# A change to a kernel

A Trainium2 kernel in raw Bass. Each change is traced through the code before it is run; then its result is given, and at the end why.

## The inputs

From the reference program:

~~~python
D_MODEL = 1024
BATCH = 1
SEQ = 1024
DEPTH = 1
DEC_BATCH = 1
DEC_SEQ = 32
PAST_LEN = 2048
CHUNK = 64
HEAD_DIM = 64
N_SB_HEADS = 8
N_SWA_HEADS = 8
N_SWA_KV_HEADS = 2
SWA_GROUP = N_SWA_HEADS // N_SWA_KV_HEADS
WINDOW = 128
N_BAND = WINDOW // CHUNK + 1
SB_BLOCK = 128
SB_WIDTH = N_SB_HEADS * HEAD_DIM
SWA_WIDTH = N_SWA_HEADS * HEAD_DIM
SWA_KV_WIDTH = N_SWA_KV_HEADS * HEAD_DIM
MIX_WIDTH = SB_WIDTH + SWA_WIDTH
IN_WIDTH = 3 * SB_WIDTH + SWA_WIDTH + 2 * SWA_KV_WIDTH
SPLITS = (SB_WIDTH, 2 * SB_WIDTH, 3 * SB_WIDTH, 3 * SB_WIDTH + SWA_WIDTH,
          3 * SB_WIDTH + SWA_WIDTH + SWA_KV_WIDTH)
N_KEYS = 128
N_EXPERTS = N_KEYS * N_KEYS
N_PEER_HEADS = 8
PEER_QUERY_DIM = 256
PEER_HALF = PEER_QUERY_DIM // 2
PEER_TOPK = 16
PEER_BLOCK = 128
RMS_EPS = 1e-6
kernel_name = 'stickbreak_swa_peer_streaming_step'
_drawn_inputs = setup_inputs
def setup_inputs(seed: int = 0) -> dict:
    key = jax.random.key(seed)
    ks = jax.random.split(key, 20)
    def nrm(k, shape, scale):
        return jax.random.normal(k, shape, jnp.float32) * scale
    return {
        'x_prompt': nrm(ks[0], (BATCH, SEQ, D_MODEL), 1.0),
        'x_sample': nrm(ks[1], (DEC_BATCH, DEC_SEQ, D_MODEL), 1.0),
        'cache_sb_k': nrm(ks[2], (DEPTH, DEC_BATCH, PAST_LEN, N_SB_HEADS, HEAD_DIM), 1.0),
        'cache_sb_v': nrm(ks[3], (DEPTH, DEC_BATCH, PAST_LEN, N_SB_HEADS, HEAD_DIM), 1.0),
        'cache_swa_k': nrm(ks[4], (DEPTH, DEC_BATCH, WINDOW, N_SWA_KV_HEADS, HEAD_DIM), 1.0),
        'cache_swa_v': nrm(ks[5], (DEPTH, DEC_BATCH, WINDOW, N_SWA_KV_HEADS, HEAD_DIM), 1.0),
        'norm_mix': 1.0 + nrm(ks[6], (DEPTH, D_MODEL), 0.1),
        'w_in': nrm(ks[7], (DEPTH, D_MODEL, IN_WIDTH), D_MODEL ** -0.5),
        'swa_sinks': nrm(ks[8], (DEPTH, N_SWA_HEADS), 1.0),
        'norm_sb_out': 1.0 + nrm(ks[9], (DEPTH, SB_WIDTH), 0.1),
        'norm_swa_out': 1.0 + nrm(ks[10], (DEPTH, SWA_WIDTH), 0.1),
        'w_out': nrm(ks[11], (DEPTH, MIX_WIDTH, D_MODEL), MIX_WIDTH ** -0.5),
        'norm_ffn': 1.0 + nrm(ks[12], (DEPTH, D_MODEL), 0.1),
        'w_peer_q': nrm(ks[13], (DEPTH, D_MODEL, N_PEER_HEADS * PEER_QUERY_DIM), D_MODEL ** -0.5),
        'peer_keys_1': nrm(ks[14], (DEPTH, N_KEYS, PEER_HALF), PEER_HALF ** -0.5),
        'peer_keys_2': nrm(ks[15], (DEPTH, N_KEYS, PEER_HALF), PEER_HALF ** -0.5),
        'peer_u': nrm(ks[16], (DEPTH, N_EXPERTS, D_MODEL), D_MODEL ** -0.5),
        'peer_v': nrm(ks[17], (DEPTH, N_EXPERTS, D_MODEL), 0.5),
        'norm_final': 1.0 + nrm(ks[18], (D_MODEL,), 0.1),
    }
def setup_inputs(seed=0):
    import zlib
    import numpy as np
    out = dict(_drawn_inputs(seed))
    spreads = {}
    factors = {}
    for name, (base, spread) in spreads.items():
        noise = np.random.default_rng([zlib.crc32(name.encode()), seed]).standard_normal(out[name].shape)
        drawn = base * np.exp(spread * noise) if base else spread * noise
        out[name] = __import__('jax').numpy.asarray(drawn.astype(out[name].dtype))
    for name, factor in factors.items():
        out[name] = (out[name] * factor).astype(out[name].dtype)
    return out
~~~

## The kernel

This version passes the check below. Parts that the changes do not touch are left out, as marked.

~~~python
from contextlib import ExitStack
import numpy as np
import concourse.bass as bass
from concourse import mybir
ALU = mybir.AluOpType
ACT = mybir.ActivationFunctionType
AXX = mybir.AxisListType.X
F32 = mybir.dt.float32
U32 = mybir.dt.uint32
P = 128
DM = 1024
DK = DM // P
SEQ = 1024
NT = SEQ // P
TS = 32
TOK = SEQ + TS
# ... lines 17 to 26 left out
PH = 8
TOPK = 16
NKEY = 128
QH = 128
EPS = 1e-6
SCALE = HD ** -0.5
MASKED = -1e30
LOWEST = -3.0e38
PAIR_ROWS = [(a, TOPK // (a + 1)) for a in range(TOPK)]
NCAND = sum(n for _, n in PAIR_ROWS)
RING = 8
# ... lines 38 to 43 stand in the diff
    before = (s[:, None] < s[None, :]).astype(np.float32)
    c = {
        "ident": np.eye(P, dtype=np.float32),
        "neg_suffix": -suffix,
        "neg_ones": -np.ones((P, P), np.float32),
        "visible": before,
        "hidden": np.tile((1 - before) * np.float32(MASKED), (1, 4)).astype(np.float32),
        "rank_iota": np.tile(np.arange(NCAND, dtype=np.float32), (P, 1)),
# ... lines 52 to 58 left out
    first = np.where((k >= 0)[None, None, :], bias, MASKED)
# ... lines 60 to 62 left out
    c["fold"] = np.tile(np.eye(TS, dtype=np.float32), (P // TS, 1))
    c["alibi_sample"] = (-slopes[None, :, None] * dist[:, None, :]).astype(np.float32).reshape(TS, -1)
    return c
def rsqrt_guess(nc, act, mean, work, out):
    nc.scalar.activation(work, mean, ACT.Ln)
    act.drain()
    return nc.scalar.activation(out, work, ACT.Exp, scale=-0.5)
def rsqrt_newton(nc, dve, mean, guess, work, out):
    nc.vector.tensor_tensor(work, guess, guess, ALU.mult)
    dve.drain()
    nc.vector.tensor_tensor(work, work, mean, ALU.mult)
    dve.drain()
    nc.vector.tensor_scalar(work, work, -0.5, 1.5, ALU.mult, ALU.add)
    dve.drain()
    return nc.vector.tensor_tensor(out, work, guess, ALU.mult)
def hold(engine, sem, value):
    engine.wait_ge(sem, value)
    engine.nop(nofuse=True)
# ... lines 81 to 84 left out
def projection_phase(nc, io):
    with ExitStack() as ctx:
        sb = lambda name, shape: ctx.enter_context(nc.sbuf_tensor(name, shape, F32))
        ps = lambda name, shape: ctx.enter_context(nc.psum_tensor(name, shape, F32))
        sem = lambda name: ctx.enter_context(nc.semaphore(name))
        ident = sb("p1_ident", [P, P])
        g_mix = sb("g_mix", [P, DK])
        x_in = sb("x_in", [P, 4, DM])
        squares = sb("squares", [P, 2, DM])
        stat = sb("p1_stat", [P, 4, 6])
        xnT = sb("xnT", [P, DK, TOK])
        w = sb("w_cols", [P, 2, DK, P])
        stage = sb("stage", [P, 2, TOK])
# ... lines 98 to 100 left out
        s_const = sem("p1_const")
        s_x = [sem(f"x_loaded{s}") for s in range(4)]
        s_sq = sem("squares_summed")
        s_mean = sem("mean_ready")
        s_guess = sem("guess_ready")
        s_xs = sem("x_scaled")
        s_xT = sem("x_turned")
        s_xnT = sem("xnT_free")
        s_w = [sem(f"w_loaded{s}") for s in range(2)]
        s_mm = sem("projected")
        s_evA = sem("stage_by_act")
        s_evD = sem("stage_by_dve")
        s_st = [sem(f"stage_stored{s}") for s in range(2)]
        s_tr = sem("natural_turned")
        s_nat = sem("natural_ready")
        s_ns = [sem(f"natural_stored{s}") for s in range(2)]
        block = ctx.enter_context(nc.Block())
        def tiles(engine, step, later=None):
            with engine.Fori(0, NT // 4) as four:
                for s in range(4):
                    step(four * 4 + s, s, four, P)
                    if later and s > 0:
                        later(four * 4 + (s - 1), s - 1, P)
                if later:
                    later(four * 4 + 3, 3, P)
            step(NT, 0, NT // 4, TS)
            if later:
                later(NT, 0, TS)
# ... lines 129 to 141 left out
        def _(sp):
            sp.dma_start(ident[:], io["ident"]).then_inc(s_const, 16)
            sp.dma_start(g_mix[:], io["norm_mix"].rearrange("o (k p) -> p (o k)", p=P),
                         allow_slow_non_contiguous=True).then_inc(s_const, 16)
            for t in range(NT + 1):
# ... lines 147 to 149 left out
                sp.dma_start(x_in[0:rows, t % 4, :], src).then_inc(s_x[t % 4], 16)
# ... lines 151 to 155 left out
            with sp.Fori(0, C_END // 2 - 1) as pair:
                for s in range(2):
                    sp.wait_ge(s_mm, pair * 2 + (s + 1))
                    load_w(pair * 2 + (s + 2), s)
        @block.scalar
        def _(act):
            act.preload_act_table_set("natural_log_exp_and_others")
            def square(t, s, turn, rows):
                act.wait_ge(s_x[s], (turn + 1) * 16)
                nc.scalar.activation(squares[0:rows, s % 2, :], x_in[0:rows, s, :], ACT.Square,
                                     accum_out=stat[0:rows, s, 0:1]).then_inc(s_sq, 1)
                act.wait_ge(s_mean, t + 1)
                rsqrt_guess(nc, act, stat[0:rows, s, 1:2], stat[0:rows, s, 2:3],
                            stat[0:rows, s, 3:4]).then_inc(s_guess, 1)
            tiles(act, square)
            act.sem_inc(s_evA, 2)
            def evacuate(c, s, pair, kv, lo):
                act.wait_ge(s_mm, c + 1)
                act.wait_ge(s_st[s], pair * 16)
                act.wait_ge(s_tr, {C_QSB: 2, C_QSW: 10, C_KVSW: 10}[lo] if kv is None or lo == C_KVSW else kv + 1)
                scale = SCALE if kv is None else 1.0
                nc.scalar.activation(stage[:, s, 0:512], acc[s][:, 0:512], ACT.Copy, scale=scale)
                nc.scalar.activation(stage[:, s, SEQ:TOK], acc[s][:, 1024:1024 + TS], ACT.Copy,
                                     scale=scale).then_inc(s_evA, 1)
# ... lines 180 to 255 left out
            def store(c, s, pair, kv, lo):
                pool.wait_ge(s_evA, c + 3)
                pool.wait_ge(s_evD, c + 3)
                pool.dma_start(io["projT"][c, :, :], stage[:, s, :]).then_inc(s_st[s], 16)
# ... lines 260 to 271 left out
def attention_phase(nc, io):
    with ExitStack() as ctx:
        sb = lambda name, shape: ctx.enter_context(nc.sbuf_tensor("at_" + name, shape, F32))
        ps = lambda name, shape: ctx.enter_context(nc.psum_tensor("at_" + name, shape, F32))
        sem = lambda name: ctx.enter_context(nc.semaphore(name))
        ident = sb("ident", [P, P])
# ... lines 278 to 290 left out
        soft = sb("soft", [P, DM])
# ... lines 292 to 308 left out
        stat = sb("tail_stat", [P, 6, 2])
# ... lines 310 to 327 left out
        S = {n: sem("a_" + n) for n in names}
        block = ctx.enter_context(nc.Block())
        def tiles(engine, step):
            for t in range(3):
                step(t, t)
            with engine.Fori(3, NT) as t:
                step(t, 3)
# ... lines 335 to 369 left out
            def tile(t, past):
                hold(sync, S["z"], sync.snap(n) + 1)
                for half in range(2):
                    rows = slice(half * HD, (half + 1) * HD)
                    src = io["projT"][0:4, rows, bass.ds(t * P, P)].rearrange("c p t -> p c t")
                    sync.dma_start(q_pad[rows, :, half, :], src).then_inc(S["q"], 16)
                hold(sync, S["q"], (t + 1) * 32)
                key_block(sync, t, t, n, load_k)
                if not past:
                    load_later_constants()
                if past:
                    key_block(sync, t, t - 1, n, load_k)
                if past > 1:
                    key_block(sync, t, t - 2, n, load_k)
                older_blocks(sync, t, past, n, load_k)
# ... lines 385 to 580 left out
            def tile(t, past):
                if past:
                    key_block(act, t, t, n, diagonal_beside_tail)
                    key_block(act, t, t - 1, n, previous_beside_window)
                else:
                    key_block(act, t, t, n, pair)
                    window(t * 2, 0, P, 2 * P)
                if past > 1:
                    key_block(act, t, t - 2, n, second_beside_window)
                    older_blocks(act, t, past, n, pair)
                else:
                    window(t * 2 + 1, 1, P, 2 * P)
# ... lines 593 to 720 left out
            def tile(t, past):
                if past:
                    dve.wait_ge(S["bias"], 16)
                    key_block(dve, t, t, n, diagonal_beside_tail)
                    key_block(dve, t, t - 1, n, previous_beside_window)
                else:
                    key_block(dve, t, t, n, diagonal)
                    dve.wait_ge(S["late_const"], 6 * 16)
                    window(t * 2, 0, P, 2 * P, bias(0))
                if past > 1:
                    key_block(dve, t, t - 2, n, second_beside_window)
                    older_blocks(dve, t, past, n, earlier)
                else:
                    window(t * 2 + 1, 1, P, 2 * P, bias(1))
# ... lines 735 to 764 left out
        def _(pe):
            pe.wait_ge(S["const"], 5 * 16)
            n = counter(pe)
            def scores(n):
                pe.wait_ge(S["k"], n * 16 + 16)
                for m in range(4):
                    last = nc.tensor.matmul(z[:, bass.ds((n % 2) * 1024 + m * 256, 256)], kT[:, m, :],
                                            q_pad[:, m, :, :].rearrange("p a q -> p (a q)"),
                                            start=(m % 2 == 0), stop=False, skip_group_check=True)
                last.then_inc(S["z"], 1)
# ... lines 775 to 876 left out
            for name in ("z", "tri", "pv"):
                pe.sem_inc(S[name], 1)
# ... lines 879 to 918 left out
            with pe.Fori(1, 5) as g:
# ... lines 920 to 934 left out
                for b in range(4):
                    out = z[:, b * 256:(b + 1) * 256]
                    nc.tensor.matmul(out, neg_suffix[:], sp[:, b * 256:(b + 1) * 256], start=False, stop=False,
                                     skip_group_check=True)
                    for b2 in range(b + 1, 4):
                        nc.tensor.matmul(out, neg_ones[:], sp[:, b2 * 256:(b2 + 1) * 256], start=False, stop=False,
                                         skip_group_check=True)
                    last = nc.tensor.matmul(out, neg_ones[:], later[:, 0:256], start=False, stop=True,
                                            skip_group_check=True)
# ... lines 944 to 946 left out
                for b in range(4):
                    for hd in range(NH):
                        last = nc.tensor.matmul(o_sb[0:TS, hd * HD:(hd + 1) * HD],
                                                probs[:, b * 256 + hd * TS:b * 256 + (hd + 1) * TS],
                                                cache_v[:, b, hd * HD:(hd + 1) * HD], start=False, stop=False,
                                                skip_group_check=True)
# ... lines 953 to 961 left out
def expert_phase(nc, io):
    with ExitStack() as ctx:
        def sb(name, shape, dt=F32):
            return ctx.enter_context(nc.sbuf_tensor("ex_" + name, shape, dt))
        ps = lambda name, shape: ctx.enter_context(nc.psum_tensor("ex_" + name, shape, F32))
        sem = lambda name: ctx.enter_context(nc.semaphore("e_" + name))
        ident = sb("ident", [P, P])
        fold = sb("fold", [P, TS])
        iota = sb("iota", [P, NCAND])
        g_final = sb("g_final", [P, DM])
# ... lines 972 to 979 stand in the diff
        val = sb("val", [P, 2, TOPK])
        ind = sb("ind", [P, 2, TOPK], U32)
        indf = sb("indf", [P, 2, TOPK])
        row = sb("row", [P, TOPK])
        cand = sb("cand", [P, 2, NCAND])
        cand_cut = sb("cand_cut", [P, NCAND])
        best = sb("best", [P, TOPK])
# ... lines 987 to 1212 stand in the diff
                        n = PAIR_ROWS[r][1]
                        nc.vector.tensor_scalar(o[:, at:at + n], b[:, 0:n], a[:, r:r + 1], None, ALU.add)
                        at += n
                    nc.vector.tensor_tensor(o[:, at:at + 6].rearrange("p (r n) -> p r n", r=3),
                                            a[:, 5:8].unsqueeze(2).broadcast_to([P, 3, 2]),
                                            b[:, 0:2].unsqueeze(1).broadcast_to([P, 3, 2]), ALU.add)
# ... lines 1219 to 1226 stand in the diff
                nc.vector.tensor_tensor(pick[:], iota[:].unsqueeze(1).broadcast_to(full),
# ... lines 1228 to 1339 stand in the diff
    "sb_k_prompt": (1, 1, SEQ, NH, HD), "sb_v_prompt": (1, 1, SEQ, NH, HD),
    "swa_k_prompt": (1, 1, WIN, 2, HD), "swa_v_prompt": (1, 1, WIN, 2, HD),
    "sb_k_sample": (1, 1, TS, NH, HD), "sb_v_sample": (1, 1, TS, NH, HD),
    "swa_k_sample": (1, 1, WIN, 2, HD), "swa_v_sample": (1, 1, WIN, 2, HD),
}
SCRATCH = {
    "projT": (C_END, P, TOK),
    "nat": (TOK, NATW),
    "h": (TOK, DM),
    "xn2": (TOK, DM),
    "xn2T": (NT + 1, P, DK * P),
}
INPUT_SHAPES = {
    "x_prompt": (SEQ, DM), "x_sample": (TS, DM), "cache_sb_k": (PAST, SBW), "cache_sb_v": (PAST, SBW),
# ... lines 1354 to 1363 stand in the diff
    import concourse.bacc as _bacc
    from concourse.bass_utils import run_bass_kernel_spmd as _run
    nc = _bacc.Bacc("TRN2", target_bir_lowering=False, num_devices=1)
    arrays = lay_out(inputs)
    io = {n: nc.dram_tensor(n, a.shape, F32, kind="ExternalInput").ap() for n, a in arrays.items()}
    for n, shape in OUTPUTS.items():
        io[n] = nc.dram_tensor(f"out_{n}", shape, F32, kind="ExternalOutput").ap()
    for n, shape in SCRATCH.items():
        io[n] = nc.dram_tensor(f"scratch_{n}", shape, F32, kind="Internal").ap()
# ... lines 1373 to 1376 left out
~~~

## The check

Each version is built for the chip and then run in the instruction-level simulator with its race detector on. The run must end, and the outputs must be finite and agree with the reference within bounds. A version can fail by a data race, a semaphore race, a deadlock, NaN or inf, wrong values, a read of memory that it has not written, or a refusal by the build. The simulator fills memory that was never written with NaN and refuses most reads of bytes that still belong to an earlier tile. The race detector takes semaphore waits and drains, with what follows from them, as order. Queue order serves between TensorE's matmuls and transposes, except in the row-tile case below; on another engine it does not order a compute instruction's write after an earlier compute instruction's read, whatever the distance. It also counts as data races, when nothing orders them, two engines on one PSUM bank and 32-partition quadrant, reads included; two matmuls from different row tiles of one tiling mode into one bank and quadrant; and two Pool instructions in which different Q7 cores both read or both write the same 16 partitions, the cores being counted from each operand's start partition. A wait on an engine's compute instruction covers its earlier compute instructions. Most reads of SBUF or PSUM bytes last written under another tensor's name are refused, padding included.

## Change 1, to the kernel above

~~~diff
--- before.py
+++ after.py
@@ -38,6 +38,14 @@
 SLOTS = PH * TOPK
 COPIES = P // TS
 PART = TOPK // COPIES
+GROUPS = P // TS
+BATCH = 4
+UNITS = NT * PH + 2
+TILE_TICKS = PH * 4
+ROUTES = (NT + 1) * PH
+ROUTE_LEAD = 12
+def route_start(m):
+    return 7 * m // 2 - ROUTE_LEAD
 def constants():
     s = np.arange(P)
     suffix = (s[:, None] >= s[None, :]).astype(np.float32)
@@ -972,8 +980,7 @@
         w_q = sb("w_q", [P, DK, PH * 2 * QH])
         keys = sb("keys", [P, 2, QH])
         keysT = sb("keysT", [P, 2, NKEY])
-        xT_first = sb("xT_first", [P, DK, P])
-        xT = sb("xT", [P, DK, P])
+        xT = sb("xT", [P, 2, DK, P])
         q = sb("q", [P, 2 * QH])
         qT = sb("qT", [P, 2, P])
         cut = sb("cut", [P, 2, NKEY])
@@ -987,226 +994,178 @@
         pos = sb("pos", [P, TOPK], U32)
         posf = sb("posf", [P, TOPK])
         pick = sb("pick", [P, TOPK, NCAND])
-        idxf = sb("idxf", [P, TOPK])
         gate = sb("gate", [P, TOPK])
         soft = sb("soft", [P, 3])
-        idx_all = sb("idx_all", [P, (NT + 1) * SLOTS], U32)
-        gate_all = sb("gate_all", [P, (NT + 1) * SLOTS])
-        idx = sb("idx", [P, 2, TOPK], U32)
-        idx_sample = sb("idx_sample", [P, 2, TOPK], U32)
-        u_row = sb("u_row", [P, RING, DM])
-        v_row = sb("v_row", [P, RING, DM])
-        hid = sb("hid", [P, 2, TOPK])
-        act_hid = sb("act_hid", [P, 2, TOPK])
-        weight = sb("weight", [P, 2, TOPK])
-        diag = sb("diag", [P, 2, TOPK, P])
-        x_tok = sb("x_tok", [P, DM])
+        packed = sb("packed", [P, TOPK, 2])
+        idx = sb("idx", [P, UNITS, TOPK], U32)
+        gates = sb("gates", [P, UNITS, TOPK])
+        uv = sb("uv", [P, RING, 2 * DM])
+        hid = sb("hid", [P, 4, BATCH])
+        act_hid = sb("act_hid", [P, 4, BATCH])
+        gate_fold = sb("gate_fold", [P, 2, TOPK, TS])
+        diag = sb("diag", [P, 4, BATCH, TS])
+        x_rep = sb("x_rep", [P, 2, GROUPS, DM])
         h = sb("h", [P, DM])
-        y = sb("y", [P, DM])
         y_out = sb("y_out", [P, DM])
         stat = sb("stat", [P, 6])
         y_acc = ps("y_acc", [P, DM])
-        x_ps = ps("x_ps", [P, DM])
         q_ps = ps("q_ps", [P, 512])
         qT_ps = ps("qT_ps", [P, 512])
-        s_ps = ps("s_ps", [P, 1024])
-        names = """idx shared xT_first w_q_first w_q const keys_turn keys_copied xT q qe qt qTe scores best gate_exp routed
-                   dot gelu weight diag vmm x_in x_ps h_in y_zero y squares mean guess y_out y_stored""".split()
+        s_ps = ps("s_ps", [P, 512])
+        sel_ps = ps("sel_ps", [P, 512])
+        names = """const keys_turn keys_copied w_q_first w_q xT q qe qt qTe scores cut best gate_exp packed sel routed
+                   gate_fold dot diag vmm h_in y squares mean guess y_out y_stored""".split()
         S = {n: sem(n) for n in names}
-        S_U = [sem(f"u_row{i}") for i in range(RING)]
-        S_V = [sem(f"v_row{i}") for i in range(RING)]
-        DOT0 = RING
-        VMM0 = RING + TOPK
+        S_UV = [sem(f"uv_row{i}") for i in range(RING)]
+        S_X = [sem(f"x_rep{i}") for i in range(2)]
         block = ctx.enter_context(nc.Block())
-        def tiles(engine, tile):
-            tile(0, P)
-            with engine.Fori(1, NT) as t:
-                tile(t, P)
-            tile(NT, TS)
-        def units(engine, t, rows, unit):
-            if rows == TS:
-                for e in range(2):
-                    unit(t * PH + e, e, [], e == 0)
-            elif isinstance(t, int):
-                def both(head):
-                    return [(2 * head + 1, head + 1, xT_first, head + 1, 0), (2 * head + 2, head + PH, xT, head, 1)]
-                with engine.Fori(0, PH // 2 - 1) as pair:
-                    for e in range(2):
-                        unit(pair * 2 + e, e, both(pair * 2 + e), False)
-                unit(PH - 2, 0, both(PH - 2), False)
-                unit(PH - 1, 1, [(2 * PH - 1, 2 * PH - 1, xT, PH - 1, 0)], False)
-            else:
-                def two(pair, opens):
-                    for e in range(2):
-                        head = pair * 2 + e
-                        unit(t * PH + head, e, [(t * PH + head + PH, t * PH + head + PH, xT, head, 0)],
-                             opens and e == 0)
-                two(0, True)
-                with engine.Fori(1, PH // 2) as pair:
-                    two(pair, False)
-        def share(table, e, c):
-            per_head = table[c * TS:(c + 1) * TS, NT * SLOTS:].rearrange("p (h k) -> p h k", h=PH)
-            return per_head[:, 4 * e:4 * e + 4, c * PART:(c + 1) * PART]
-        def shared(table, e, c):
-            return table[c * TS:(c + 1) * TS, e, :].rearrange("p (h k) -> p h k", h=4)
+        def route_at(tick, stage):
+            m = (2 * (tick - stage + ROUTE_LEAD) + 6) // 7
+            return m if 0 <= m < ROUTES and route_start(m) + stage == tick else None
+        def finish_at(tick, stage):
+            t, r = divmod(tick - stage - TILE_TICKS, TILE_TICKS)
+            if tick - stage == UNITS * 4:
+                return NT
+            return t if r == 0 and 0 <= t < NT else None
+        def rows_of(t):
+            return P if t < NT else TS
+        def groups_of(u):
+            return range(BATCH) if u < NT * PH else [0] * BATCH
         @block.sync
         def _(sync):
             for dst, src in ((ident[:], io["ident"]), (fold[:], io["fold"]), (iota[:], io["rank_iota"]),
                              (g_final[:], io["norm_final"].partition_broadcast(P)),
                              (keys[:, 0, :], io["peer_keys_1"]), (keys[:, 1, :], io["peer_keys_2"])):
                 sync.dma_start(dst, src).then_inc(S["const"], 16)
-            for cols in (slice(0, 2 * QH), slice(2 * QH, 2 * PH * QH)):
-                sync.dma_start(w_q[:, :, cols], io["w_peer_q"].rearrange("(k p) n -> p k n", p=P)[:, :, cols]
-                               ).then_inc(S["w_q" if cols.start else "w_q_first"], 16)
-                if cols.start == 0:
-                    sync.dma_start(xT_first[:].rearrange("p k t -> p (k t)"), io["xn2T"][0, :, :]
-                                   ).then_inc(S["xT_first"], 16)
             def load_xT(t):
-                if not (isinstance(t, int) and t == 1):
-                    hold(sync, S["q"], t * PH)
-                sync.dma_start(xT[:].rearrange("p k t -> p (k t)"), io["xn2T"][t, :, :]).then_inc(S["xT"], 16)
-            def load_x(t, rows, tokens):
-                hold(sync, S["x_ps"], t)
-                for first in range(0, P, rows):
-                    sync.dma_start(x_tok[first:first + rows, :], io["xn2"][tokens, :]).then_inc(S["x_in"], 16)
-            def load_h(t, rows, tokens):
-                if not isinstance(t, int) or t > 0:
+                if t >= 2:
+                    hold(sync, S["q"], (t - 1) * PH)
+                sync.dma_start(xT[:, t % 2, :, :].rearrange("p k t -> p (k t)"), io["xn2T"][t, :, :]
+                               ).then_inc(S["xT"], 16)
+            def load_x(t):
+                if t >= 2:
+                    hold(sync, S["dot"], (t - 1) * TILE_TICKS * BATCH)
+                for c in range(COPIES):
+                    rows = slice(c * TS, (c + 1) * TS)
+                    if t < NT:
+                        sync.dma_start(x_rep[rows, t % 2, :, :], io["xn2"][t * P:(t + 1) * P, :].rearrange(
+                            "(j i) d -> i j d", i=TS)).then_inc(S_X[t % 2], 16)
+                    else:
+                        sync.dma_start(x_rep[rows, t % 2, 0, :], io["xn2"][SEQ:TOK, :]).then_inc(S_X[t % 2], 16)
+            def load_h(t):
+                if t:
                     hold(sync, S["y_stored"], t * 16)
-                sync.dma_start(h[0:rows, :], io["h"][tokens, :]).then_inc(S["h_in"], 16)
-            def store(t, rows, dst):
+                sync.dma_start(h[0:rows_of(t), :], io["h"][t * P:t * P + rows_of(t), :]).then_inc(S["h_in"], 16)
+            def store(t):
                 hold(sync, S["y_out"], t + 1)
-                sync.dma_start(dst, y_out[0:rows, :]).then_inc(S["y_stored"], 16)
-            prompt = io["y_prompt"].rearrange("a t d -> (a t) d")
-            load_x(0, P, slice(0, P))
+                dst = io["y_prompt"][0, t * P:(t + 1) * P, :] if t < NT else io["y_sample"][0, :, :]
+                sync.dma_start(dst, y_out[0:rows_of(t), :]).then_inc(S["y_stored"], 16)
+            w_q_rows = io["w_peer_q"].rearrange("(k p) n -> p k n", p=P)
+            sync.dma_start(w_q[:, :, 0:2 * QH], w_q_rows[:, :, 0:2 * QH]).then_inc(S["w_q_first"], 16)
+            load_xT(0)
+            sync.dma_start(w_q[:, :, 2 * QH:], w_q_rows[:, :, 2 * QH:]).then_inc(S["w_q"], 16)
             load_xT(1)
-            load_h(0, P, slice(0, P))
-            with sync.Fori(1, NT) as t:
-                load_x(t, P, bass.ds(t * P, P))
-                load_xT(t + 1)
-                store(t - 1, P, prompt[bass.ds(t * P - P, P), :])
-                load_h(t, P, bass.ds(t * P, P))
-            load_x(NT, TS, slice(SEQ, TOK))
-            store(NT - 1, P, prompt[SEQ - P:SEQ, :])
-            load_h(NT, TS, slice(SEQ, TOK))
-            store(NT, TS, io["y_sample"].rearrange("a t d -> (a t) d"))
+            load_x(0)
+            load_x(1)
+            load_h(0)
+            for t in range(1, NT + 1):
+                if t < NT:
+                    load_xT(t + 1)
+                store(t - 1)
+                load_h(t)
+                if t < NT:
+                    load_x(t + 1)
+            store(NT)
             sync.wait_ge(S["y_stored"], (NT + 1) * 16)
         @block.gpsimd
         def _(pool):
-            def experts(u, e, routed):
-                hold(pool, S["routed"], routed)
-                nc.gpsimd.tensor_copy(idx[:, e, :], idx_all[:, bass.ds(u * TOPK, TOPK)]).then_inc(S["idx"], 1)
-                hold(pool, S["idx"], u + 1)
-            def gather_u(u, rows_of, e, k):
-                hold(pool, S["dot"], u * TOPK + (k + 1 + DOT0 - RING))
-                pool.indirect_dma_start(u_row[:, k % RING, :], None, io["peer_u"],
-                                        bass.IndirectOffsetOnAxis(ap=rows_of[:, e, k:k + 1], axis=0),
-                                        ).then_inc(S_U[k % RING], 16)
-            def gather_v(u, rows_of, e, k):
-                hold(pool, S["vmm"], u * TOPK + (k + 1 + VMM0 - RING))
-                pool.indirect_dma_start(v_row[:, k % RING, :], None, io["peer_v"],
-                                        bass.IndirectOffsetOnAxis(ap=rows_of[:, e, k:k + 1], axis=0),
-                                        ).then_inc(S_V[k % RING], 16)
-            def unit(u, e, table, next_table, next_routed):
-                for k in range(RING, TOPK):
-                    gather_u(u, table, e, k)
-                for k in range(RING):
-                    gather_v(u, table, e, k)
-                if next_table is idx:
-                    experts(u + 1, 1 - e, next_routed)
-                elif next_table is idx_sample:
-                    hold(pool, S["shared"], 1)
-                for k in range(RING, TOPK):
-                    gather_v(u, table, e, k)
-                    if next_table is not None:
-                        gather_u(u + 1, next_table, 1 - e, k - RING)
-            experts(0, 0, 2)
-            for k in range(RING):
-                gather_u(0, idx, 0, k)
-            with pool.Fori(0, PH // 2) as pair:
-                for e in range(2):
-                    unit(pair * 2 + e, e, idx, idx, 2 * (pair * 2 + e + 1) + 1)
-            with pool.Fori(PH // 2, NT * PH // 2 - 1) as pair:
-                for e in range(2):
-                    unit(pair * 2 + e, e, idx, idx, pair * 2 + e + 3)
-            unit(NT * PH - 2, 0, idx, idx, NT * PH + 1)
-            unit(NT * PH - 1, 1, idx, idx_sample, None)
-            unit(NT * PH, 0, idx_sample, idx_sample, None)
-            unit(NT * PH + 1, 1, idx_sample, None, None)
+            for u in range(UNITS):
+                hold(pool, S["routed"], u + 1 if u < NT * PH else NT * PH + 4 * (u - NT * PH + 1))
+                for s in range(TOPK):
+                    g = u * TOPK + s
+                    if g >= RING:
+                        hold(pool, S["vmm"], g - RING + 1)
+                    pool.indirect_dma_start(uv[:, g % RING, :], None, io["peer_uv"],
+                                            bass.IndirectOffsetOnAxis(ap=idx[:, u, s:s + 1], axis=0),
+                                            ).then_inc(S_UV[g % RING], 16)
         @block.scalar
         def _(act):
-            def route_queries(m):
+            act.wait_ge(S["keys_turn"], 1)
+            nc.scalar.activation(keysT[:].rearrange("p f n -> p (f n)"), qT_ps[:, 0:2 * NKEY],
+                                 ACT.Copy).then_inc(S["keys_copied"], 1)
+            def batch(tick):
+                u, ring = tick // 4, tick % 4
+                act.wait_ge(S["dot"], (tick + 1) * BATCH)
+                nc.scalar.activation(act_hid[:, ring, :], hid[:, ring, :], ACT.Gelu)
+                act.wait_ge(S["gate_fold"], u + 1)
+                act.drain()
+                for i in range(BATCH):
+                    made = nc.scalar.activation(diag[:, ring, i, :], gate_fold[:, u % 2, ring * BATCH + i, :], ACT.Copy,
+                                                scale=act_hid[:, ring, i:i + 1])
+                made.then_inc(S["diag"], 1)
+            def copy_q(m):
                 act.wait_ge(S["q"], m + 1)
                 nc.scalar.activation(q[:], q_ps[:, 0:2 * QH], ACT.Copy).then_inc(S["qe"], 1)
+            def copy_qT(m):
                 act.wait_ge(S["qt"], m + 1)
                 nc.scalar.activation(qT[:].rearrange("p f t -> p (f t)"), qT_ps[:, 0:2 * P],
                                      ACT.Copy).then_inc(S["qTe"], 1)
-            def route_gates(m):
+            def exp_gate(m):
                 act.wait_ge(S["best"], m + 1)
                 nc.scalar.activation(gate[:], best[:], ACT.Exp, bias=soft[:, 0:1],
                                      accum_out=soft[:, 1:2]).then_inc(S["gate_exp"], 1)
-            act.sem_inc(S["qe"], 1)
-            act.wait_ge(S["keys_turn"], 1)
-            nc.scalar.activation(keysT[:].rearrange("p f n -> p (f n)"), qT_ps[:, 0:2 * NKEY],
-                                 ACT.Copy).then_inc(S["keys_copied"], 1)
-            route_queries(0)
-            route_gates(0)
-            def finish(t, rows):
+            def square(t):
                 act.wait_ge(S["y"], t + 1)
-                nc.scalar.activation(y_out[0:rows, :], y[0:rows, :], ACT.Square,
-                                     accum_out=stat[0:rows, 0:1]).then_inc(S["squares"], 1)
+                nc.scalar.activation(y_out[0:rows_of(t), :], h[0:rows_of(t), :], ACT.Square,
+                                     accum_out=stat[0:rows_of(t), 0:1]).then_inc(S["squares"], 1)
+            def guess(t):
+                rows = rows_of(t)
                 act.wait_ge(S["mean"], t + 1)
                 rsqrt_guess(nc, act, stat[0:rows, 1:2], stat[0:rows, 2:3], stat[0:rows, 3:4]).then_inc(S["guess"], 1)
-            def tile(t, rows):
-                act.wait_ge(S["x_in"], t * 16 + (16 if rows == P else 16 * COPIES))
-                act.wait_ge(S["dot"], t * SLOTS + DOT0)
-                nc.scalar.activation(x_ps[:], x_tok[:], ACT.Copy).then_inc(S["x_ps"], 1)
-                def unit(u, e, routes, opens):
-                    for r, *_ in routes:
-                        route_queries(r)
-                    if opens:
-                        finish(t - 1, P)
-                    act.wait_ge(S["dot"], u * TOPK + (TOPK + DOT0))
-                    nc.scalar.activation(act_hid[:, e, :], hid[:, e, :], ACT.Gelu).then_inc(S["gelu"], 1)
-                    act.wait_ge(S["vmm"], u * TOPK + (VMM0 - TOPK))
-                    act.wait_ge(S["weight"], u + 1)
-                    for k in range(TOPK):
-                        made = nc.scalar.activation(diag[:, e, k, 0:rows], (ident if rows == P else fold)[:], ACT.Copy,
-                                                    scale=weight[:, e, k:k + 1])
-                        if k % 4 == 3:
-                            made.then_inc(S["diag"], 1)
-                    for r, *_ in routes:
-                        route_gates(r)
-                units(act, t, rows, unit)
-            tiles(act, tile)
-            finish(NT, TS)
+            for tick in range(-ROUTE_LEAD, UNITS * 4 + 3):
+                if 0 <= tick < UNITS * 4:
+                    batch(tick)
+                for stage, step in ((5, exp_gate), (1, copy_qT), (0, copy_q)):
+                    if (m := route_at(tick, stage)) is not None:
+                        step(m)
+                for stage, step in ((1, guess), (0, square)):
+                    if (t := finish_at(tick, stage)) is not None:
+                        step(t)
         @block.vector
         def _(dve):
-            dve.sem_inc(S["dot"], DOT0)
-            dve.sem_inc(S["routed"], 1)
             dve.wait_ge(S["const"], 6 * 16)
-            def top16(values, rest, out, where):
-                for v, o in zip(values, out):
-                    nc.vector.max(o[:, 0:8], v)
-                dve.drain()
-                for v, r, o, w in zip(values, rest, out, where):
-                    nc.vector.max_index(w[:, 0:8], o[:, 0:8], v)
-                    nc.vector.match_replace(r, o[:, 0:8], v, LOWEST)
-                dve.drain()
-                for r, o in zip(rest, out):
-                    nc.vector.max(o[:, 8:16], r)
-                dve.drain()
-                for r, o, w in zip(rest, out, where):
-                    nc.vector.max_index(w[:, 8:16], o[:, 8:16], r)
-                dve.drain()
-            def route(m, u, bank):
-                hold(dve, S["scores"], m + 1)
-                scores = s_ps[:, bank * 512:bank * 512 + 2 * NKEY]
-                top16([scores[:, f * NKEY:(f + 1) * NKEY] for f in range(2)], [cut[:, f, :] for f in range(2)],
-                      [val[:, f, :] for f in range(2)], [ind[:, f, :] for f in range(2)])
+            def batch(tick):
+                u, ring = tick // 4, tick % 4
+                t = u // PH if u < NT * PH else NT
+                if tick % TILE_TICKS == 0:
+                    dve.wait_ge(S_X[t % 2], (t // 2 + 1) * 16 * COPIES)
+                for i, j in enumerate(groups_of(u)):
+                    g = tick * BATCH + i
+                    dve.wait_ge(S_UV[g % RING], (g // RING + 1) * 16)
+                    row_u = uv[:, g % RING, 0:DM]
+                    nc.vector.tensor_tensor_reduce(row_u, row_u, x_rep[:, t % 2, j, :], 1.0, 0.0, ALU.mult, ALU.add,
+                                                   hid[:, ring, i:i + 1]).then_inc(S["dot"], 1)
+            def first_eight(m):
+                dve.wait_ge(S["scores"], m + 1)
+                for f in range(2):
+                    nc.vector.max(val[:, f, 0:8], s_ps[:, f * NKEY:(f + 1) * NKEY])
+                dve.drain()
+                for f in range(2):
+                    scores = s_ps[:, f * NKEY:(f + 1) * NKEY]
+                    nc.vector.max_index(ind[:, f, 0:8], val[:, f, 0:8], scores)
+                    last = nc.vector.match_replace(cut[:, f, :], val[:, f, 0:8], scores, LOWEST)
+                last.then_inc(S["cut"], 1)
+            def second_eight(m):
+                for f in range(2):
+                    nc.vector.max(val[:, f, 8:16], cut[:, f, :])
+                dve.drain()
+                for f in range(2):
+                    nc.vector.max_index(ind[:, f, 8:16], val[:, f, 8:16], cut[:, f, :])
+                dve.drain()
                 nc.vector.tensor_copy(indf[:], ind[:])
                 dve.drain()
                 nc.vector.tensor_scalar(row[:], indf[:, 0, :], float(NKEY), None, ALU.mult)
-                dve.drain()
+            def candidates(m):
                 for o, a, b in ((cand[:, 0, :], val[:, 0, :], val[:, 1, :]), (cand[:, 1, :], row, indf[:, 1, :])):
                     at = 0
                     for r in range(5):
@@ -1219,8 +1178,16 @@
                     nc.vector.tensor_scalar(o[:, at + 6:at + 14], a[:, 8:16], b[:, 0:1], None, ALU.add)
                     assert at + 14 == NCAND
                 dve.drain()
-                top16([cand[:, 0, :]], [cand_cut[:]], [best], [pos])
-                nc.vector.tensor_scalar(soft[:, 0:1], best[:, 0:1], -1.0, None, ALU.mult).then_inc(S["best"], 1)
+                nc.vector.max(best[:, 0:8], cand[:, 0, :])
+                dve.drain()
+                nc.vector.max_index(pos[:, 0:8], best[:, 0:8], cand[:, 0, :])
+                nc.vector.match_replace(cand_cut[:], best[:, 0:8], cand[:, 0, :], LOWEST)
+                dve.drain()
+                nc.vector.max(best[:, 8:16], cand_cut[:])
+                nc.vector.tensor_scalar(soft[:, 0:1], best[:, 0:1], -1.0, None, ALU.mult)
+                dve.drain()
+                nc.vector.max_index(pos[:, 8:16], best[:, 8:16], cand_cut[:]).then_inc(S["best"], 1)
+            def pack(m):
                 nc.vector.tensor_copy(posf[:], pos[:])
                 dve.drain()
                 full = [P, TOPK, NCAND]
@@ -1228,112 +1195,125 @@
                                         posf[:].unsqueeze(2).broadcast_to(full), ALU.is_equal)
                 dve.drain()
                 nc.vector.tensor_tensor(pick[:], pick[:], cand[:, 1, :].unsqueeze(1).broadcast_to(full), ALU.mult)
-                dve.drain()
-                nc.vector.tensor_reduce(idxf[:], pick[:], AXX, ALU.add)
-                dve.drain()
-                nc.vector.tensor_copy(idx_all[:, bass.ds(u * TOPK, TOPK)], idxf[:])
                 dve.wait_ge(S["gate_exp"], m + 1)
                 nc.vector.reciprocal(soft[:, 2:3], soft[:, 1:2])
                 dve.drain()
-                nc.vector.tensor_scalar(gate_all[:, bass.ds(u * TOPK, TOPK)], gate[:], soft[:, 2:3], None,
-                                        ALU.mult).then_inc(S["routed"], 1)
-            route(0, 0, 0)
-            def finish(t, rows):
+                dve.wait_ge(S["sel"], m)
+                nc.vector.tensor_reduce(packed[:, :, 0], pick[:], AXX, ALU.add)
+                nc.vector.tensor_scalar(packed[:, :, 1], gate[:], soft[:, 2:3], None, ALU.mult).then_inc(S["packed"], 1)
+            def spread(m):
+                dve.wait_ge(S["sel"], m + 1)
+                if m < NT * PH:
+                    of = sel_ps[:, 0:32].rearrange("p (j q two) -> p q j two", j=GROUPS, q=BATCH)
+                    to = lambda table: table[:, m, :].rearrange("p (q j) -> p q j", q=BATCH)
+                    nc.vector.tensor_copy(to(idx), of[:, :, :, 0])
+                    nc.vector.tensor_copy(to(gates), of[:, :, :, 1]).then_inc(S["routed"], 1)
+                else:
+                    e, hh = divmod(m - NT * PH, 4)
+                    of = sel_ps[:, 0:8].rearrange("p (q two) -> p q two", q=BATCH)
+                    to = lambda table: table[:, NT * PH + e, hh * BATCH:(hh + 1) * BATCH]
+                    nc.vector.tensor_copy(to(idx), of[:, :, 0])
+                    nc.vector.tensor_copy(to(gates), of[:, :, 1]).then_inc(S["routed"], 1)
+            def fold_gates(u):
+                if u >= 2:
+                    dve.wait_ge(S["diag"], (u - 1) * 4)
+                dve.drain()
+                full = [P, TOPK, TS]
+                nc.vector.tensor_tensor(gate_fold[:, u % 2, :, :], fold[:].unsqueeze(1).broadcast_to(full),
+                                        gates[:, u, :].unsqueeze(2).broadcast_to(full), ALU.mult
+                                        ).then_inc(S["gate_fold"], 1)
+            def add_h(t):
+                rows = rows_of(t)
                 dve.wait_ge(S["h_in"], t * 16 + 16)
-                dve.wait_ge(S["vmm"], t * SLOTS + ((SLOTS if rows == P else 2 * TOPK) + VMM0))
-                nc.vector.tensor_tensor(y[0:rows, :], y_acc[0:rows, :], h[0:rows, :], ALU.add)
-                dve.drain()
-                dve.sem_inc(S["y"], 1)
+                dve.wait_ge(S["vmm"], (t + 1) * TILE_TICKS * BATCH if t < NT else UNITS * TOPK)
+                nc.vector.tensor_tensor(h[0:rows, :], y_acc[0:rows, :], h[0:rows, :], ALU.add).then_inc(S["y"], 1)
+            def mean(t):
+                rows = rows_of(t)
                 dve.wait_ge(S["squares"], t + 1)
                 nc.vector.tensor_scalar(stat[0:rows, 1:2], stat[0:rows, 0:1], 1.0 / DM, EPS,
                                         ALU.mult, ALU.add).then_inc(S["mean"], 1)
+            def scale_y(t):
+                rows = rows_of(t)
                 dve.wait_ge(S["guess"], t + 1)
                 rsqrt_newton(nc, dve, stat[0:rows, 1:2], stat[0:rows, 3:4], stat[0:rows, 4:5], stat[0:rows, 5:6])
                 dve.drain()
-                nc.vector.scalar_tensor_tensor(y_out[0:rows, :], y[0:rows, :], stat[0:rows, 5:6], g_final[0:rows, :],
+                nc.vector.scalar_tensor_tensor(y_out[0:rows, :], h[0:rows, :], stat[0:rows, 5:6], g_final[0:rows, :],
                                                ALU.mult, ALU.mult).then_inc(S["y_out"], 1)
-            def zero(t, rows):
-                dve.drain()
-                nc.vector.memset(y_acc[0:rows, :], 0.0).then_inc(S["y_zero"], 1)
-            def tile(t, rows):
-                if rows < P:
-                    for e in range(2):
-                        for c in range(COPIES):
-                            nc.vector.tensor_copy(shared(idx_sample, e, c), share(idx_all, e, c))
-                    dve.drain()
-                    dve.sem_inc(S["shared"], 1)
-                hold(dve, S["x_ps"], t + 1)
-                def unit(u, e, routes, opens):
-                    for k in range(TOPK):
-                        dve.wait_ge(S_U[k % RING], u * 32 + (k // RING + 1) * 16)
-                        slot = u_row[:, k % RING, :]
-                        nc.vector.tensor_tensor_reduce(slot, slot, x_ps[:], 1.0, 0.0, ALU.mult, ALU.add,
-                                                       hid[:, e, k:k + 1]).then_inc(S["dot"], 1)
-                    if opens:
-                        finish(t - 1, P)
-                        zero(t, rows)
-                    hold(dve, S["gelu"], u + 1)
-                    if rows == P:
-                        nc.vector.tensor_tensor(weight[:, e, :], act_hid[:, e, :],
-                                                gate_all[:, bass.ds(u * TOPK, TOPK)], ALU.mult).then_inc(S["weight"], 1)
-                    else:
-                        for c in range(COPIES):
-                            nc.vector.tensor_tensor(shared(weight, e, c), shared(act_hid, e, c),
-                                                    share(gate_all, e, c), ALU.mult)
-                        dve.drain()
-                        dve.sem_inc(S["weight"], 1)
-                    for m, of, _, _, bank in routes:
-                        route(m, of, bank)
-                units(dve, t, rows, unit)
-            zero(0, P)
-            tiles(dve, tile)
-            finish(NT, TS)
+            for tick in range(-ROUTE_LEAD, UNITS * 4 + 3):
+                if 0 <= tick < UNITS * 4:
+                    batch(tick)
+                for stage, step in ((2, scale_y), (1, mean), (0, add_h)):
+                    if (t := finish_at(tick, stage)) is not None:
+                        step(t)
+                for stage, step in ((8, spread), (6, pack), (5, candidates), (4, second_eight), (3, first_eight)):
+                    if (m := route_at(tick, stage)) is not None:
+                        step(m)
+                if tick % 4 == 2 and 0 <= tick // 4 + 1 < UNITS:
+                    fold_gates(tick // 4 + 1)
         @block.tensor
         def _(pe):
-            pe.sem_inc(S["vmm"], VMM0)
             pe.wait_ge(S["const"], 6 * 16)
             for f in range(2):
                 last = nc.tensor.transpose(qT_ps[:, f * NKEY:(f + 1) * NKEY], keys[:, f, :], ident[:])
             last.then_inc(S["keys_turn"], 1)
             pe.wait_ge(S["keys_copied"], 1)
-            def route(m, x, head, bank):
-                pe.wait_ge(S["qe"], m + 1)
+            def queries(m):
+                t, head = divmod(m, PH)
+                if head == 0:
+                    pe.wait_ge(S["xT"], t * 16 + 16)
+                if m == 0:
+                    pe.wait_ge(S["w_q_first"], 16)
+                if m == 1:
+                    pe.wait_ge(S["w_q"], 16)
+                pe.wait_ge(S["qe"], m)
                 for k in range(DK):
-                    last = nc.tensor.matmul(q_ps[:, 0:2 * QH], x[:, k, :], w_q[:, k, bass.ds(head * 2 * QH, 2 * QH)],
+                    last = nc.tensor.matmul(q_ps[:, 0:2 * QH], xT[:, t % 2, k, :],
+                                            w_q[:, k, head * 2 * QH:(head + 1) * 2 * QH],
                                             start=(k == 0), stop=(k == DK - 1))
                 last.then_inc(S["q"], 1)
-                pe.wait_ge(S["qe"], m + 2)
+            def turn_queries(m):
+                pe.wait_ge(S["qe"], m + 1)
                 for f in range(2):
                     last = nc.tensor.transpose(qT_ps[:, f * P:(f + 1) * P], q[:, f * QH:(f + 1) * QH], ident[:])
                 last.then_inc(S["qt"], 1)
+            def scores(m):
                 pe.wait_ge(S["qTe"], m + 1)
-                pe.wait_ge(S["routed"], m + 1 - bank)
+                pe.wait_ge(S["cut"], m)
                 for f in range(2):
-                    last = nc.tensor.matmul(s_ps[:, bank * 512 + f * NKEY:bank * 512 + (f + 1) * NKEY], qT[:, f, :], keysT[:, f, :],
+                    last = nc.tensor.matmul(s_ps[:, f * NKEY:(f + 1) * NKEY], qT[:, f, :], keysT[:, f, :],
                                             start=True, stop=True)
                 last.then_inc(S["scores"], 1)
-            pe.wait_ge(S["xT_first"], 16)
-            pe.wait_ge(S["w_q_first"], 16)
-            route(0, xT_first, 0, 0)
-            pe.wait_ge(S["w_q"], 16)
-            def tile(t, rows):
-                def unit(u, e, routes, opens):
-                    for m, _, x, head, bank in routes:
-                        if x is xT:
-                            pe.wait_ge(S["xT"], t * 16 + 16)
-                        route(m, x, head, bank)
-                    hold(pe, S["y_zero"], t + 1)
-                    for k in range(TOPK):
-                        if k % 4 == 0:
-                            pe.wait_ge(S["diag"], u * 4 + (k // 4 + 1))
-                        pe.wait_ge(S_V[k % RING], u * 32 + (k // RING + 1) * 16)
-                        for b in range(2):
-                            last = nc.tensor.matmul(y_acc[0:rows, b * 512:(b + 1) * 512], diag[:, e, k, 0:rows],
-                                                    v_row[:, k % RING, b * 512:(b + 1) * 512],
-                                                    start=False, stop=True, skip_group_check=True)
-                        last.then_inc(S["vmm"], 1)
-                units(pe, t, rows, unit)
-            tiles(pe, tile)
+            def select(m):
+                pe.wait_ge(S["packed"], m + 1)
+                pe.wait_ge(S["routed"], m)
+                for j in range(GROUPS if m < NT * PH else 1):
+                    for c in range(COPIES):
+                        last = nc.tensor.matmul(sel_ps[c * TS:(c + 1) * TS, j * 8:(j + 1) * 8],
+                                                ident[:, j * TS:(j + 1) * TS],
+                                                packed[:, c * PART:(c + 1) * PART, :].rearrange("p k two -> p (k two)"),
+                                                start=True, stop=True, skip_group_check=True)
+                last.then_inc(S["sel"], 1)
+            def batch(tick):
+                u, ring = tick // 4, tick % 4
+                t = u // PH if u < NT * PH else NT
+                opens = tick % TILE_TICKS == 0
+                pe.wait_ge(S["diag"], tick + 1)
+                if opens and t:
+                    pe.wait_ge(S["y"], t)
+                for b in range(2):
+                    for i, j in enumerate(groups_of(u)):
+                        g = tick * BATCH + i
+                        last = nc.tensor.matmul(y_acc[j * TS:(j + 1) * TS, b * 512:(b + 1) * 512], diag[:, ring, i, :],
+                                                uv[:, g % RING, DM + b * 512:DM + (b + 1) * 512],
+                                                start=opens and (t < NT or i == 0), stop=False, skip_group_check=True)
+                        if b == 1:
+                            last.then_inc(S["vmm"], 1)
+            for tick in range(-ROUTE_LEAD, UNITS * 4):
+                for stage, step in ((7, select), (2, scores), (1, turn_queries), (0, queries)):
+                    if (m := route_at(tick, stage)) is not None:
+                        step(m)
+                if tick >= 0:
+                    batch(tick)
 PHASES = [projection_phase, attention_phase, expert_phase]
 OUTPUTS = {
     "y_prompt": (1, SEQ, DM), "y_sample": (1, TS, DM),
@@ -1354,10 +1334,12 @@
     "cache_swa_k": (WIN, KVW), "cache_swa_v": (WIN, KVW), "norm_mix": (1, DM), "w_in": (DM, INW),
     "swa_sinks": (1, NH), "norm_sb_out": (1, SBW), "norm_swa_out": (1, SBW), "w_out": (2 * SBW, DM),
     "norm_ffn": (1, DM), "w_peer_q": (DM, PH * 2 * QH), "peer_keys_1": (NKEY, QH), "peer_keys_2": (NKEY, QH),
-    "peer_u": (NKEY * NKEY, DM), "peer_v": (NKEY * NKEY, DM), "norm_final": (1, DM),
+    "norm_final": (1, DM),
 }
 def lay_out(inputs):
     arrays = {n: np.ascontiguousarray(inputs[n]).reshape(shape) for n, shape in INPUT_SHAPES.items()}
+    rows = [np.asarray(inputs[n]).reshape(NKEY * NKEY, DM) for n in ("peer_u", "peer_v")]
+    arrays["peer_uv"] = np.concatenate(rows, axis=1)
     arrays.update(constants())
     return arrays
 def kernel(**inputs):
~~~

### Trace

1. Hunks in order.
 - Constants: `GROUPS` 4, `BATCH` 4, `UNITS` 66, `TILE_TICKS` 32, `ROUTES` 72, and `route_start`.
 - SBUF: `xT` gets two slots. `uv` replaces `u_row`/`v_row`. New tables are `packed`, `gates`, `gate_fold` and `x_rep`; `idx` and `diag` are reshaped.
 - PSUM: `x_ps` goes, `s_ps` shrinks to one bank, `sel_ps` is new.
 - Semaphores: `cut`, `packed`, `sel`, `gate_fold`, `S_UV` and `S_X` are new. `xT_first` goes.
 - Sync: unrolled loads with `load_xT(0)` and `load_xT(1)` up front.
 - Pool: one gather per slot from `peer_uv`.
 - ACT, DVE and PE: tick schedules. Routing is cut into stages 0 to 8, and `top16` is dissolved.
 - `lay_out`: `peer_uv` is concatenated from `peer_u` and `peer_v`.

2. Space, in bytes per partition.
 - ident, fold, iota and g_final are 512+128+200+4096 = 4936.
 - w_q 65536, keys and keysT 2048, xT 8192, and q, qT, cut 3072 give 83784.
 - val, ind, indf 384, row 64, cand and cand_cut 600, best, pos, posf 192, pick 3200, gate and soft 76, packed 128 give 88428.
 - idx and gates 8448, uv 65536, hid and act_hid 128, gate_fold 4096, diag 2048, x_rep 32768, h and y_out 8192, stat 24 give 209668.
 - The usable size is about 208 KiB, so it fits with about 3,100 to spare.
 - PSUM holds y_acc with two banks and four single banks, six of eight.

3. Tick arithmetic. `route_start` gives m=0 → -12, m=1 → -9, m=2 → -5, m=71 → 236. In `route_at`, even m gives 7m+6 and odd m gives 7m+5 before `//7`, so every route is found. Spread(m) falls near 3.5m-4. Unit 0 is folded at tick -2, after spread at -4. Unit 64 is folded at 254, after spread(67) at 230. Unit 65 is folded at 258, after 244.

4. Could the ring of 8 deadlock? Gather g holds `vmm` ≥ g-7. Dots of tick T need `vmm` up to 4T-4, which is PE tick T-2. PE tick T-2 needs `diag` T-1, which needs the dots of T-2. At tick 32t the DVE runs `batch` and then `add_h(t-1)`, waiting `vmm` 128t from PE tick 32t-1. PE's opener then waits `y` ≥ t. No cycle appears.

5. Is `diag[:, ring]` overwritten while PE reads it? ACT does not wait on `vmm` itself. Its wait `dot` ≥ 4T+4 follows `S_UV`, which follows the gather's hold on `vmm` ≥ 4T-4. Ticks up to T-2 are therefore finished, and the same ring slot was last read at T-4. The same chain orders `hid`, and PE's `uv` read follows `diag` ← `dot` ← `S_UV`.

6. Is the layout right? `sel_ps[c*32+i, j*8..]` takes `packed[j*32+i, c*4..]`. Spread writes slot q*4+j. Batch q uses group j with `x_rep[..., j, :]` and output rows j*32. The indices agree. `start=` at the opener clears each bank and quadrant once per tile, and for samples only at i = 0. Whether sample columns 32 to 127 of `xn2T[8]` hold finite values lies in left-out lines.

7. `y_out` and `h`: ACT's square waits `y`, which follows `h_in`, which follows the hold on `y_stored`. That closes the overwrite of a row being stored.

8. Does `xT` share one semaphore over two DMAs in flight? `load_xT(0)` and `load_xT(1)` issue with only the `w_q` DMA between them, with no hold, and both increment `S["xT"]`. PE's `pe.wait_ge(S["xT"], t * 16 + 16)` asks for 16 at t=0. The Trainium skill, in "DMA: Bandwidth & Descriptors", says that completions of one issuing engine are not FIFO and that two in-flight DMAs on one semaphore can fill each other's count. The wait for 16 can thus be met partly by the second load. The large `w_q` transfer before the second makes this unlikely in time, but nothing orders it. This is a semaphore-race candidate.

9. DVE same-engine dependences at stage borders. The removed `top16` ended with `dve.drain()`, and that drain leaves the tail of `candidates`; `first_eight` and `second_eight` end without a drain too.
 - Before tick 0 no `batch` runs. Route 0 has `first_eight` at -9, `second_eight` at -8, `candidates` at -7, `pack` at -6 and `spread` at -4.
 - Route 1 starts at -9, so its `first_eight` is at -6, placed after `pack(0)`.
 - `fold_gates` needs tick%4 == 2. Tick -6 qualifies by remainder, but -6//4+1 = -1 fails the range test.

10. Border -9 to -8. `match_replace(cut[:, f, :], ...)` for f=0,1 ends with `.then_inc(S["cut"], 1)`. The next DVE instruction is `nc.vector.max(val[:, f, 8:16], cut[:, f, :])`. Is there a wait or drain between? `second_eight` begins with the max at once. `S["cut"]` is waited only by PE, in `scores`, and no DVE wait stands between the write and this read. The read of `cut` is unordered with its write.

11. Border -8 to -7. `tensor_scalar(row[:], ...)` is last in `second_eight`. The old drain after it is deleted, and `candidates` reads `row` some instructions later with none between.

12. Border -7 to -6. `max_index(pos[:, 8:16], ...).then_inc(S["best"], 1)` is immediately followed by `nc.vector.tensor_copy(posf[:], pos[:])` in `pack`. The DVE's wait on `gate_exp`, which would cover it, comes only after `posf` has been used. The two instructions are adjacent.

13. Does DVE queue order serve here? The Trainium skill, in "VectorE: DVE Perf Modes", states that the pipeline flush does not make a same-engine read-after-write safe and that a following op can read the tail stale. The check counts waits and drains as order, and queue order only between TensorE instructions. So steps 10 to 12 stand as races.

14. Do the batches close it in steady state? Batch T's wait on `S_UV` reaches back only to dots of T-2, not to the stage run in T-1. Even there many borders have no formal order; at some a drain of `fold_gates` or `scale_y` falls between.

15. Other DVE places. `fold_gates` drains before reading `gates`. `pack` waits `sel` ≥ m before `packed` is overwritten. `best` is rewritten only after `gate_exp`. These close.

16. Ranking. The missing drains at `cut`, `row` and `pos` occur in route 0 on every schedule, with nothing between `pos` and its reader. The `xT` semaphore sharing is also real, but its second increment lands late, behind the large `w_q` load. The likely first report is a data race on the DVE's `cut` or `pos`, with a semaphore race as the runner-up.

Verdict before the run: it fails with a data race (chance of passing: 8 in 100).

### Result

The version failed with a semaphore race.

~~~text
SemaphoreRace: PE (I-18865) waits for semaphore $184 e_xT >= 16, which can be met by SP (I-4315) (incremented it to 16) and also by SP (I-4317) (incremented it to 32): on hardware the wait may pass after either.
~~~

## Trying a fix

Step 8 found it: `load_xT(0)` and `load_xT(1)` are SP's I-4315 and I-4317, and PE's I-18865 is the wait for 16 at tile 0. Each `xT` slot needs its own semaphore. Steps 10 to 12 name further unordered DVE reads, closed by three drains.

~~~diff
--- before.py
+++ after.py
@@ -1014,9 +1014,10 @@
         s_ps = ps("s_ps", [P, 512])
         sel_ps = ps("sel_ps", [P, 512])
-        names = """const keys_turn keys_copied w_q_first w_q xT q qe qt qTe scores cut best gate_exp packed sel routed
+        names = """const keys_turn keys_copied w_q_first w_q q qe qt qTe scores cut best gate_exp packed sel routed
                    gate_fold dot diag vmm h_in y squares mean guess y_out y_stored""".split()
         S = {n: sem(n) for n in names}
         S_UV = [sem(f"uv_row{i}") for i in range(RING)]
         S_X = [sem(f"x_rep{i}") for i in range(2)]
+        S_XT = [sem(f"xT{i}") for i in range(2)]
         block = ctx.enter_context(nc.Block())
         def route_at(tick, stage):
@@ -1042,5 +1043,5 @@
                     hold(sync, S["q"], (t - 1) * PH)
                 sync.dma_start(xT[:, t % 2, :, :].rearrange("p k t -> p (k t)"), io["xn2T"][t, :, :]
-                               ).then_inc(S["xT"], 16)
+                               ).then_inc(S_XT[t % 2], 16)
             def load_x(t):
                 if t >= 2:
@@ -1157,4 +1158,5 @@
                 last.then_inc(S["cut"], 1)
             def second_eight(m):
+                dve.drain()
                 for f in range(2):
                     nc.vector.max(val[:, f, 8:16], cut[:, f, :])
@@ -1167,4 +1169,5 @@
                 nc.vector.tensor_scalar(row[:], indf[:, 0, :], float(NKEY), None, ALU.mult)
             def candidates(m):
+                dve.drain()
                 for o, a, b in ((cand[:, 0, :], val[:, 0, :], val[:, 1, :]), (cand[:, 1, :], row, indf[:, 1, :])):
                     at = 0
@@ -1189,4 +1192,5 @@
                 nc.vector.max_index(pos[:, 8:16], best[:, 8:16], cand_cut[:]).then_inc(S["best"], 1)
             def pack(m):
+                dve.drain()
                 nc.vector.tensor_copy(posf[:], pos[:])
                 dve.drain()
@@ -1261,5 +1265,5 @@
                 t, head = divmod(m, PH)
                 if head == 0:
-                    pe.wait_ge(S["xT"], t * 16 + 16)
+                    pe.wait_ge(S_XT[t % 2], (t // 2 + 1) * 16)
                 if m == 0:
                     pe.wait_ge(S["w_q_first"], 16)
~~~

On one slot, the load for tile t+2 is issued after `q` reaches 8(t+1), so after PE's wait for tile t; the counts 16 to 80 match. One more semaphore is used and no SBUF. The drains order `cut`, `row` and `pos` and wait on nothing else, so no deadlock is added. The remaining risk is a fault hidden so far, such as sample columns 32 to 127 of `xn2T[8]`. Chance of passing: 82 in 100.

The patched version passed the check.

The run confirms that both slots' counts match and that the drains fit; the patched version was not run on a chip. The patch cures the fault: it gives each `xT` slot its own semaphore and keeps both prefetches in flight. It gives up one semaphore. A semaphore for each slot is one way, not the only one: holding each load until `S["xT"]` has the full count of the loads before it would also order the increments, but the two prefetches would no longer be in flight together (not run). No run tested the three drains alone, so none is proven to be needed for the pass. The printed lines show no other place to mend.

## Why change 1 failed

The Trainium skill's "DMA: Bandwidth & Descriptors" gives the rule: engines finish independently, so increments of a later DMA can fill a count while an engine still owes part of an earlier one. `queries(0)` could then read a partly landed `xT`. That is real harm, though no run here was on a chip.

The kernel before gave the first load its own `xT_first`, and held each reload of `xT` on `q`.

The trace in hindsight. Step 8 found the exact pair and rule, but called it "unlikely in time". Step 16 then demoted it because "its second increment lands late, behind the large `w_q` load". Timing is no order: the second load's increments are ordered neither after PE's wait nor after the increments it counts.

Step 16 also never placed the two candidates in dependency order. PE meets the `e_xT` wait in `queries(0)` at tick -12. `first_eight(0)` waits for `scores(0)`, so the `cut` access at tick -9 comes after it. That favours the semaphore race as the first report, though the moment at which the detector reports is not printed.

Step 8 stopped at t=0. `load_xT(2)` is held on `q` ≥ 8; whether its increments could help meet PE's wait for 32 was not traced. In the patched version that load uses the other slot's semaphore than `load_xT(1)`.

Steps 10 to 12 hold by the printed lines. Whether those DVE reads would have been reported alone was not run.

To carry over. When two DMAs increment one semaphore, check that the increments of the later one are ordered after the consumer's wait for the earlier one, or after the increments which that wait counts; either order is enough. A large transfer between them is not an order, and the earliest wait in dependency order should be weighed before later data races.
